# A change to a kernel

A Trainium2 kernel in raw Bass. Each change is traced through the code before it is run; then its result is given, and at the end why.

## The inputs

From the reference program:

~~~python
D_MODEL = 1024
BATCH = 1
SEQ = 256
DEPTH = 2
N_A = DEPTH // 2
N_B = DEPTH - N_A
HEAD_DIM = 64
MIX_WIDTH = D_MODEL
MEM_HEADS = 4
MEM_WIDTH = MEM_HEADS * HEAD_DIM
MEM_LEN = 256
CONV_CH = MIX_WIDTH - MEM_WIDTH
CONV_K = 3
NSA_HEADS = CONV_CH // HEAD_DIM
NSA_KV_GROUPS = 2
NSA_HPG = NSA_HEADS // NSA_KV_GROUPS
N_BRANCH = 3
NSA_Q_WIDTH = NSA_HEADS * HEAD_DIM
NSA_GATE_WIDTH = NSA_HEADS * N_BRANCH
CMP_LEN = 32
CMP_STRIDE = 16
CMP_HIDDEN = 256
SEL_BLOCK = 64
SEL_TOPK = 16
N_LOCAL_SEL = 2
WINDOW = 512
Q_BLOCK = 128
REL_BUCKETS = 32
REL_MAX_DIST = 1024
FF_DIM = 4 * D_MODEL
EPS = 1e-6
NEG = -1e30
FORCE_SCORE = 1e4
DEPTH_2 = 1
CHUNK = 64
NORM_EPS = 1e-6
RWKV_HEAD = 64
RWKV_WIDTH = D_MODEL
RWKV_HEADS = RWKV_WIDTH // RWKV_HEAD
DECAY_LORA = 64
AAA_LORA = 64
GATE_LORA = 128
RWKV_GN_EPS = 64e-5
RWKV_SPLITS = (RWKV_WIDTH, 2 * RWKV_WIDTH, 3 * RWKV_WIDTH, 3 * RWKV_WIDTH + DECAY_LORA, 3 * RWKV_WIDTH + DECAY_LORA + AAA_LORA)
SSD_WIDTH = 2 * D_MODEL
def setup_inputs(seed=0):
    out = dict(first_inputs(seed))
    for name, value in second_inputs(seed + 1).items():
        if name != "x":
            out[name + "_2"] = value
    return out
def setup_inputs(seed=0):
    import zlib
    import numpy as np
    out = dict(_drawn_inputs(seed))
    spreads = {}
    factors = {'b_q_gain': 5.214,
     'k_gain': 3.906,
     'mem_norm': 4.303,
     'mem_q_gain': 8.0,
     'mem_k_gain': 4.683,
     'b_gate_2': 3.558,
     'rwkv_w_decay_2': 4.713,
     'rwkv_k_k_2': 8.729,
     'rwkv_ln_g_2': 5.847,
     'rwkv_ln_b_2': 8.0,
     'ssd_norm_g_2': 3.428,
     'b_router_group_2': 38.469,
     'b_router_expert_2': 42.945,
     'cmp_pos': 2.811,
     'rwkv_r_k_2': 4.353,
     'ffn_norm_g_2': 4.361}
    for name, (base, spread) in spreads.items():
        noise = np.random.default_rng([zlib.crc32(name.encode()), seed]).standard_normal(out[name].shape)
        drawn = base * np.exp(spread * noise) if base else spread * noise
        out[name] = jnp.asarray(drawn.astype(out[name].dtype))
    for name, factor in factors.items():
        out[name] = (out[name] * factor).astype(out[name].dtype)
    return out
~~~

## The kernel

This version passes the check below. Parts that the changes do not touch are left out, as marked.

~~~python
from contextlib import ExitStack, contextmanager
import numpy as np
import concourse.bass as bass
from concourse import mybir
F32 = mybir.dt.float32
F32R = mybir.dt.float32r
BF16 = mybir.dt.bfloat16
I32 = mybir.dt.int32
ALU = mybir.AluOpType
ACT = mybir.ActivationFunctionType
AX = mybir.AxisListType
P = 128
S = 256
NT = S // P
D = 1024
KD = D // P
HD = 64
NEG = -1e30
EPS = 1e-6
CONV_CH = 768
NH = CONV_CH // HD
G = 2
HPG = NH // G
MW = 256
MH = MW // HD
M = 256
FF = 4096
NBK = 32
CMP_L, CMP_S = 32, 16
NC = S // CMP_S - 1
CMP_H = 256
RW = 1024
RH = RW // HD
RC = RW // P
LORA = 64
R_COLS = 3 * RW + 2 * LORA + P
SW = 2048
SH = SW // HD
SG = 4
SN = 128
XBC = SW + 2 * SG * SN
KAPPA = float(np.exp(-0.5))
GN_EPS = 64e-5
NE, NG, EPG, DE = 32, 4, 8, 512
RING = 4
SLOTS = 128
FAR = 1024.0
UC = 512
# ... lines 49 to 53 left out
def constants():
# ... lines 55 to 60 left out
    level = []
    for b in (1, 2, 4, 8, 16, 32, 64):
        blk = i // b
# ... lines 64 to 70 stand in the diff
    parts["headsel"] = np.arange(2)[None, :] == (i // HD)[:, None]
    parts["cmp_rows"] = (i[:, None] + P * np.arange(NT)[None, :]) >= CMP_L - 1
    parts["desc4"] = np.broadcast_to(4.0 - np.arange(4), (P, 4))
# ... lines 74 to 82 left out
    return np.concatenate([np.asarray(v, np.float32) for v in parts.values()], 1), at
class Chain:
    def __init__(self, eng, sem):
        self.eng, self.sem, self.n = eng, sem, 0
# ... lines 87 to 92 left out
    pe.matmul(dst, left[0], right[0], start=start, stop=False, skip_group_check=inside)
    pe.matmul(dst, left[0], right[1], start=False, stop=False, skip_group_check=inside)
    return pe.matmul(dst, left[1], right[0], start=False, stop=stop, skip_group_check=inside)
class Stream:
    def __init__(self, slots, sems):
        self.slots, self.sems = slots, sems
        self.src = []
        self.need = {}
        self.done = {}
# ... lines 102 to 104 left out
        for n, src in enumerate(self.src):
# ... lines 106 to 109 left out
        _, kc, cols = self.src[n]
# ... lines 111 to 114 left out
    def load(self, sp, n):
        src, kc, cols = self.src[n]
        before = [u for u in range(n - RING, -1, -RING) if self.src[u] is not None][:1]
        if before and before[0] in self.done:
            sp.wait_ge(*self.done[before[0]])
# ... lines 120 to 125 left out
def program(nc, a, out, at, dumps=()):
    with ExitStack() as ctx:
        seen = {}
        def sb(name, shape, dt=F32, on=None):
            seen[name] = seen.get(name, 0) + 1
            name = name if seen[name] == 1 else f"{name}_{seen[name]}"
            return (on or ctx).enter_context(nc.sbuf_tensor(name, shape, dt))
        used, cooling = [], []
        def sem(name):
            used.append(nc.alloc_semaphore(name=f"{name}_{len(seen)}_{len(used)}"))
            return used[-1]
# ... lines 137 to 149 left out
        ps = ctx.enter_context(nc.psum_tensor("ps", [P, 8, 512], F32))
# ... lines 151 to 155 left out
        def c_(name):
            lo, hi = at[name]
            return const[:, lo:hi]
        ident = c_("ident")
# ... lines 160 to 165 left out
                    def _(sp):
                        sp.dma_start(dd, t[tuple(slice(None) for _ in t.shape)]).then_inc(ds, 16)
                        sp.wait_ge(ds, 16)
        stream = Stream(slots, [ctx.enter_context(nc.semaphore(f"weights_landed_{s}")) for s in range(RING)])
# ... lines 170 to 178 left out
        def columns(w, c0, c1, rows=D):
# ... lines 180 to 218 left out
        def stage(name, n_jobs, produce, consume, on_vector=lambda j: j % 2 == 0, uses=(), loads=()):
# ... lines 220 to 236 left out
                def _(dve):
                    chain = Chain(dve, chain_v)
                    for j in range(n_jobs):
                        if on_vector(j):
                            dve.wait_ge(full, j + 1)
                            consume(dve, j, bank(j), chain, True).then_inc(free_v, 1)
                @block.scalar
                def _(act):
                    chain = Chain(act, chain_a)
                    for j in range(n_jobs):
                        if not on_vector(j):
                            act.wait_ge(full, j + 1)
                            consume(act, j, bank(j), chain, False).then_inc(free_a, 1)
# ... lines 250 to 257 left out
        def split_stage(name, units, consume, src, pair=None, depth=3, on_vector=lambda j: j % 2 == 0, loads=(),
                        act_then=None, dve_then=None):
# ... lines 260 to 382 left out
                        def empty(j):
                            if on_vector(j):
                                dve.wait_ge(full, j + 1)
                                consume(dve, j, bank(j), chain, True).then_inc(free_v, 1)
# ... lines 387 to 402 left out
        def token_products(u0, n_units, width=UC):
            return [(u0 + n, 0, [(n * NT + t, "token", 0, width, t, True, True) for t in range(NT)])
                    for n in range(n_units)]
        def copy(eng, vector, dst, src):
            return eng.tensor_copy(dst, src) if vector else eng.activation(dst, src, ACT.Copy)
        def feature_chunk(pe, u, c0, width, dst, src=None):
# ... lines 409 to 412 left out
        def token_tile(pe, u, c0, width, t, dst, src=None, first=True, last=True):
# ... lines 414 to 451 left out
        for name, _, n in gain_rows:
# ... lines 453 to 463 left out
        cmp2 = sb("cmp_w2", [P, 2, 2, HD], on=first)
        mem_kT = sb("mem_kT", [P, 2, MW // P, M], on=first)
        mem_v = sb("mem_v", [P, 2, M // P, MW], on=first)
# ... lines 467 to 471 left out
                def _(sp):
                    sp.wait_ge(x_landed, 16)
                    sp.wait_ge(bias_out, 16)
# ... lines 475 to 480 left out
                def _(pool):
                    pool.memset(rows[:, :, :], 0.0).then_inc(cleared, 1)
# ... lines 483 to 532 left out
        def norm(name, src, outs, scaled=None):
# ... lines 534 to 587 left out
        def head_norm(name, items, copies=()):
            sums, means, roots, scale = (sem(f"{name}_{s}") for s in ("squares", "means", "roots", "scale"))
            with meeting() as block:
# ... lines 591 to 598 left out
                def _(dve):
                    for n, (dst, src, sq, st, g, k) in enumerate(items):
                        dve.wait_ge(sums, n + 1)
                        dve.tensor_reduce(st[:, 0], sq, AX.X, ALU.add).then_inc(means, 1)
# ... lines 603 to 608 left out
                    for n, (dst, src, sq, st, g, k) in enumerate(items):
                        shape = list(src.shape)
                        dve.wait_ge(roots, n + 1)
                        dve.reciprocal(st[:, 0], st[:, 1]).then_inc(scale, 1)
                        dve.wait_ge(scale, at + 1)
                        dve.tensor_tensor(sq, src, st[:, 0].unsqueeze(3).broadcast_to(shape), ALU.mult)\
                            .then_inc(scale, 1)
                        dve.wait_ge(scale, at + 2)
# ... lines 617 to 619 left out
        def heads(v):
            return v.rearrange("p t (h d) -> p t h d", d=HD)
        def memory(memT):
            with ExitStack() as on:
                kv = sb("mem_kv", [P, 2, NT, 2 * MW], on=on)
# ... lines 625 to 627 left out
                def produce(pe, j, bank):
                    layer, t = divmod(j, NT)
# ... lines 630 to 640 left out
                def turn(pe, j, bank):
                    layer, pair = divmod(j, MW // P)
                    for t in range(NT):
                        mm = pe.transpose(bank[:, t * P:(t + 1) * P], kn[:, layer, t, pair * P:(pair + 1) * P], ident)
# ... lines 645 to 791 stand in the diff
                dst = x[:, t, half * UC:(half + 1) * UC]
                return eng.tensor_tensor(dst, dst, bank, ALU.add)
            split_stage(name, token_products(u0, 2), consume, src, on_vector=lambda j: True, depth=2)
        def turn_into(name, src, chunks, dst, dst0=0, scale=None):
# ... lines 796 to 806 left out
        def turn_into_pair(name, src, chunks, pair, scale=None):
            turned, led, left = sem(name + "_turned"), sem(name + "_hi"), sem(name + "_lo")
            with meeting() as block:
                @block.tensor
                def _(pe):
                    for c in range(chunks):
                        if c >= 8:
                            pe.wait_ge(left, c - 7)
                        for t in range(NT):
                            mm = pe.transpose(ps[:, c % 8, t * P:(t + 1) * P], src[:, t, c * P:(c + 1) * P], ident)
                        mm.then_inc(turned, 1)
                @block.scalar
                def _(act):
                    for c in range(chunks):
                        act.wait_ge(turned, c + 1)
                        act.activation(pair[0][:, c, :], ps[:, c % 8, 0:S], ACT.Copy, scale=scale(c) if scale else 1.0)\
                            .then_inc(led, 1)
                @block.vector
                def _(dve):
                    for c in range(chunks):
                        dve.wait_ge(led, c + 1)
                        dve.scalar_tensor_tensor(pair[1][:, c, :], ps[:, c % 8, 0:S], scale(c) if scale else 1.0,
                                                 pair[0][:, c, :].bitcast(F32), ALU.mult, ALU.subtract)\
                            .then_inc(left, 1)
# ... lines 831 to 965 left out
        def conv_layer():
            with ExitStack() as on:
# ... lines 968 to 970 left out
                cat = sb("cat", [P, KD, S], on=on)
# ... lines 972 to 981 left out
                with meeting() as block:
                    @block.vector
                    def _(dve):
# ... lines 985 to 999 left out
                                                         ALU.mult, ALU.add).then_inc(conv_step, 1)
                            n += nconv
                            dve.wait_ge(conv_step, n)
# ... lines 1003 to 1034 stand in the diff
                pair = sb("cmp_pairs", [P, 2, G, S], on=on2)
                flat = sb("cmp_flat", [P, 2, CMP_L // 2, G * NC], on=on2)
                u0 = unit["kv"]
# ... lines 1038 to 1079 left out
                stage("cmp1", 2, mlp1, lambda eng, j, bank, chain, vector:
                      eng.activation(hidden[:, j, :], bank[0:G * NC, 0:CMP_H], ACT.Gelu_apprx_tanh),
                      on_vector=lambda j: False, uses={u1: 0, u1 + 1: 1})
# ... lines 1083 to 1091 left out
                kc = sb("cmp_k", [NC, 1, G, HD], on=on2)
                dup = sb("kn_dup", [P, 2, NT, G, 2, HD], on=on2)
                cdup = sb("kc_dup", [NC, G, 2, HD], on=on2)
                def mlp2(pe, j, bank):
                    for g in range(G):
                        for k in range(2):
# ... lines 1098 to 1107 stand in the diff
                          st[0:NC, 2, :, 0:1], gain("k_gain", 0)[0:NC, :], 1.0)]
                for b in range(2):
                    src = heads(kv[:, :, 2 * b * P:(2 * b + 1) * P])
# ... lines 1111 to 1124 left out
                    return mm
                def take_keys(eng, j, bank, chain, vector):
                    if j == 2 * G:
# ... lines 1128 to 1134 stand in the diff
                dist = sb("dist_bias", [P, NH, 3 * P], on=on)
                q = sb("nsa_q", [P, NT, CONV_CH], on=on)
# ... lines 1137 to 1144 stand in the diff
                with ExitStack() as on2:
                    qn = sb("nsa_qn", [P, NT, CONV_CH], on=on2)
                    sq = sb("nsa_sq", [P, NT, CONV_CH], on=on2)
                    st = sb("nsa_st", [P, 2, NT, NH], on=on2)
                    def produce(pe, j, bank):
                        part, t = divmod(j, NT)
                        width = stream.src[u0 + part][2]
# ... lines 1152 to 1154 left out
                    def consume(eng, j, bank, chain, vector):
                        part, t = divmod(j, NT)
# ... lines 1157 to 1162 left out
                        return eng.activation(mq[:, t, :], bank[:, 0:MW], ACT.Copy)
                    stage("b_in", 3 * NT, produce, consume, on_vector=lambda j: False,
                          loads=[(dist[:, :, :], bass.AP(dist_row.tensor, 0, [[1, P], [512, NH], [1, 3 * P]]))],
# ... lines 1166 to 1196 stand in the diff
                lora = sb("rw_lora", [P, 2, S], on=on)
                v = sb("rw_v", [P, RC, S], on=on)
                r = sb("rw_r", [P, RC, S], on=on)
                k = sb("rw_kraw", [P, RC, S], on=on)
                u0 = unit["rwkv"]
                with ExitStack() as on2:
                    shifted = sb("rw_shifted", [P, 2, S + 1], on=on2)
                    raw = lambda j: (r, k, v, lora)[j // RC][:, j % RC, :]
                    def consume(eng, j, bank, chain, vector):
                        if j == 0:
                            chain(eng.memset(shifted[:, :, 0:1], 0.0))
                        sh = shifted[:, j % 2]
# ... lines 1209 to 1219 left out
                with ExitStack() as on2:
# ... lines 1221 to 1223 left out
                    sums = sb("rw_sums", [P, RC, NT, P + 1], on=on2)
# ... lines 1225 to 1228 left out
                        def _(sp):
                            sp.dma_start(w_da[0:LORA, :], a["rwkv_w_decay_2"][0]).then_inc(landed, 16)
                            sp.dma_start(w_da[LORA:P, :], a["rwkv_w_a_2"][0]).then_inc(landed, 16)
                            sp.wait_ge(landed, 32)
                        @block.scalar
                        def _(act):
                            act.activation(lora[0:LORA, 0, :], lora[0:LORA, 0, :], ACT.Tanh)
                            act.activation(lora[:, 1, :], lora[:, 1, :], ACT.Sigmoid)
                        @block.vector
                        def _(dve):
                            for c in range(RC):
                                dve.tensor_scalar(kk[:, c, :], k[:, c, :], col("k_k", c), None, ALU.mult)
# ... lines 1241 to 1253 left out
                        def _(act):
                            act.activation(flat(tmp), flat(kk), ACT.Square).then_inc(squares, 1)
                            for b in range(4):
                                act.wait_ge(lengths, b + 1)
                                act.activation(flat(tmp)[:, b * 512:(b + 1) * 512], ps[:, b], ACT.Sqrt).then_inc(roots, 1)
                        @block.tensor
                        def _(pe):
                            pe.wait_ge(squares, 1)
                            for b in range(4):
                                pe.matmul(ps[:, b], c_("headones"), flat(tmp)[:, b * 512:(b + 1) * 512],
                                          start=True, stop=True).then_inc(lengths, 1)
# ... lines 1265 to 1321 left out
                        def _(dve):
                            dve.tensor_copy(flat(kk), flat(dec))
# ... lines 1324 to 1339 left out
                def take(eng, j, bank, chain, vector):
                    if j == 8:
                        return copy(eng, vector, bonus[:, :, :], bank[:, 0:NT * RH].rearrange("p (t h) -> p t h", t=NT))
                    return copy(eng, vector, turns[j // 2][2][:, (j % 2) * 512:(j % 2 + 1) * 512], bank)
# ... lines 1344 to 1347 left out
        def rwkv_tiles(on, qr, bh, kh, v_tok, b_tok, k_tok, carry, ya):
# ... lines 1349 to 1413 left out
            def results(dve, chain, c, p, s):
                bank = lambda b: ps[:, 4 * p + b]
                four = lambda b: bank(b).rearrange("p (u n) -> p u n", u=4)
                if s == 0:
                    mask = c_("strict_incl").unsqueeze(1).broadcast_to([P, NT, 2 * P])
                    for n, dst in enumerate((ac, bd)):
                        for hp in range(2):
                            last = dve.tensor_tensor(dst[:, p, 2 * hp:2 * hp + 2, :],
# ... lines 1422 to 1453 left out
                def _(pe):
                    for n, (c, p, s) in enumerate(order):
                        if n >= 2:
                            pe.wait_ge(taken, n - 1)
                        products(pe, c, p, s).then_inc(made, 1)
# ... lines 1459 to 1483 left out
                    def _(sp):
                        sp.dma_start(w_g[:, :], a["rwkv_w_g_2"][0]).then_inc(landed, 16)
                        sp.dma_start(ln[:, 0, :], everywhere(a["rwkv_ln_g_2"], RW)).then_inc(landed, 16)
                        sp.dma_start(ln[:, 1, :], everywhere(a["rwkv_ln_b_2"], RW)).then_inc(landed, 16)
# ... lines 1488 to 1762 left out
        def project(name, u0, src, dst, parts=1, pair=None, depth=3, loads=()):
# ... lines 1764 to 1832 left out
                    def _(act):
                        act.wait_ge(asked, 1)
                        act.activation(t4[:, :, :], t4[:, :, :], ACT.Exp).then_inc(acted, 1)
                        act.wait_ge(asked, 2)
                        act.activation(pr[:, :, :], pr[:, :, :], ACT.Exp).then_inc(acted, 1)
# ... lines 1838 to 1897 left out
                    def _(act):
                        act.wait_ge(split, 1)
                        act.activation(h_tok[0][:, :, :], scaled[:, :, :], ACT.Copy).then_inc(split, 1)
                        act.wait_ge(split, 3)
                        act.activation(h_tok[1][:, :, :], scaled[:, :, :], ACT.Copy).then_inc(split, 1)
# ... lines 1903 to 1932 left out
                    def _(sp):
                        sp.wait_ge(taken, 3)
                        sp.dma_start(gate_row, rows[:, :, :]).then_inc(stored, 16)
                        sp.wait_ge(stored, 16)
# ... lines 1937 to 2340 left out
            mem = sb("mem", [P, NT, D], on=on)
            hb = sb("dist_rows", [NH, 512], on=on)
            with ExitStack() as on2:
                rows = sb("rows", [P, 3, P], on=on2)
# ... lines 2345 to 2414 left out
~~~

## The check

Each version is built for the chip and then run in the instruction-level simulator with its race detector on. The run must end, and the outputs must be finite and agree with the reference within bounds. A version can fail by a data race, a semaphore race, a deadlock, NaN or inf, wrong values, a read of memory that it has not written, or a refusal by the build. The simulator fills memory that was never written with NaN and refuses most reads of bytes that still belong to an earlier tile.

## Change 1, to the kernel above

~~~diff
--- before.py
+++ after.py
@@ -64,7 +64,7 @@
         lower = (blk[:, None] // 2 == blk[None, :] // 2) & (blk[:, None] % 2 == 1) & (blk[None, :] % 2 == 0)
         level.append(lower.T if b == 1 else lower)
     parts["levels"] = np.concatenate(level, 1)
-    y = 255 - np.arange(512)
+    y = np.arange(512) - 255
     hot = np.zeros((P, 512))
     hot[np.where(y >= 0, bucket_of(y), NBK), np.arange(512)] = 1
     parts["hot"] = hot
@@ -645,147 +645,198 @@
                     return mm
                 stage("mem_turn", 2 * MW // P, turn,
                       lambda eng, j, bank, chain, vector: copy(eng, vector, mem_kT[:, j // 2, j % 2, :], bank[:, 0:M]))
-        def attention(name, groups, sums):
-            items = []
-            for g, grp in enumerate(groups):
-                for h0 in range(0, len(grp["heads"]), grp["per"]):
-                    hs = grp["heads"][h0:h0 + grp["per"]]
-                    items.append((g, h0, hs, h0 + grp["per"] >= len(grp["heads"])))
+        def attention(name, items, cat, cT=None):
             n = len(items)
-            logits, top, probs, turned, turned_taken, given, combined = \
-                (sem(f"{name}_{s}") for s in ("logits", "top", "probs", "turned", "turned_taken", "given", "combined"))
-            chain_sem = sem(name + "_chain")
-            exps = [0]
-            for g, h0, hs, last in items:
-                exps.append(exps[-1] + len(hs))
+            scored, added, topped, exped, scaled, turned, taken, given, emptied, chain_sem = \
+                (sem(f"{name}_{s}") for s in ("scored", "added", "topped", "exped", "scaled", "turned", "taken",
+                                              "given", "emptied", "chain"))
+            emptied_before, given_after, added_after = [0] * (n + 1), [0] * (n + 1), [0] * (n + 1)
+            for i, it in enumerate(items):
+                emptied_before[i + 1] = emptied_before[i] + len(it["empty"])
+                given_after[i + 1] = given_after[i] + bool(it["values"])
+                added_after[i + 1] = added_after[i] + (it["kind"] != "mem")
+            small = any(it["kind"] == "c" for it in items)
             with ExitStack() as on:
-                nmax = sb(name + "_nmax", [P, 2, 4], on=on)
-                probs_sb = sb(name + "_probs", [P, 2, 512], on=on)
-                pT = sb(name + "_pT", [P, 2, 4 * P], on=on)
-                coef = sb(name + "_coef", [P, 2, 12], on=on)
-                part = sb(name + "_part", [P, CONV_CH], on=on)
-                def bank_l(i):
-                    return ps[:, i % 2]
-                def bank_t(i):
-                    return ps[:, 2 + i % 2]
-                def bank_o(g):
-                    return ps[:, 4 + 2 * (g % 2):6 + 2 * (g % 2)].rearrange("p b n -> p (b n)")
+                probs = sb(name + "_probs", [P, 2, 2 * 512], on=on)
+                pT = sb(name + "_pT", [P, 2, 8 * P], on=on)
+                top = sb(name + "_top", [P, 2, 2 * NH], on=on)
+                sums = sb(name + "_sums", [P, 2, 2 * NH], on=on)
+                coef = sb(name + "_coef", [P, 2, 2 * NH], on=on)
+                if small:
+                    padded = sb(name + "_padded", [P, NT, NH, 32], on=on)
+                    logit = sb(name + "_logit", [P, NH * NC], on=on)
+                def logits_of(i):
+                    return ps[:, 2 * (i % 2):2 * (i % 2) + 2]
+                def turn_banks():
+                    return ps[:, 4:6].rearrange("p b c -> p (b c)")
+                def out_bank(o):
+                    return ps[:, 6 + o]
+                def segments(buf, i):
+                    it = items[i]
+                    return buf[:, i % 2, 0:2 * it["per"]]
+                def packed(i):
+                    it = items[i]
+                    return probs[:, i % 2, 0:2 * it["per"] * it["keys"]]
                 with meeting() as block:
                     @block.tensor
                     def _(pe):
                         def scores(i):
-                            g, h0, hs, last = items[i]
-                            grp = groups[g]
-                            nk = sum(grp["keys"])
+                            it = items[i]
                             if i >= 2:
-                                pe.wait_ge(probs, exps[i - 1])
-                            for n_h, h in enumerate(hs):
-                                dst = bank_l(i)[:, n_h * nk:(n_h + 1) * nk]
-                                bias = grp["bias"](h) if grp["bias"] else None
-                                mm = pe.matmul(dst, grp["q"](h), grp["k"](h), start=True, stop=bias is None)
-                                if bias is not None:
-                                    mm = pe.matmul(dst, c_("flip"), bias, start=False, stop=True)
-                            mm.then_inc(logits, 1)
+                                if items[i - 2]["kind"] == "mem":
+                                    pe.wait_ge(exped, i - 1)
+                                else:
+                                    pe.wait_ge(added, added_after[i - 1])
+                            for parity, c0, width, left, right in it["scores"]:
+                                mm = pe.matmul(logits_of(i)[:, parity, c0:c0 + width], left, right, start=True, stop=True)
+                            mm.then_inc(scored, 1)
                         def turn(i):
-                            g, h0, hs, last = items[i]
-                            grp = groups[g]
-                            nk = sum(grp["keys"])
-                            pe.wait_ge(probs, exps[i + 1])
-                            if i >= 2:
-                                pe.wait_ge(turned_taken, i - 1)
-                            b = 0
-                            for n_h in range(len(hs)):
-                                k0 = 0
-                                for w in grp["keys"]:
-                                    lo = n_h * nk + k0
-                                    mm = pe.transpose(bank_t(i)[0:w, b * P:(b + 1) * P],
-                                                      probs_sb[:, i % 2, lo:lo + w], ident)
-                                    k0 += w
-                                    b += 1
+                            it = items[i]
+                            pe.wait_ge(scaled, i + 1)
+                            if i:
+                                pe.wait_ge(taken, i)
+                            if it["kind"] == "c":
+                                src = padded[:, it["t"]].rearrange("p h w -> p (h w)")
+                                blocks = NH // 4
+                            else:
+                                src, blocks = packed(i), 8
+                            for b in range(blocks):
+                                mm = pe.transpose(turn_banks()[:, b * P:(b + 1) * P], src[:, b * P:(b + 1) * P], ident)
                             mm.then_inc(turned, 1)
                         def values(i):
-                            g, h0, hs, last = items[i]
-                            grp = groups[g]
-                            pe.wait_ge(turned_taken, i + 1)
-                            if h0 == 0 and g >= 2:
-                                pe.wait_ge(combined, g - 1)
-                            b = 0
-                            for n_h, h in enumerate(hs):
-                                at_h = h * HD
-                                for kt, w in enumerate(grp["keys"]):
-                                    mm = pe.matmul(bank_o(g)[:, at_h:at_h + HD], pT[0:w, i % 2, b * P:(b + 1) * P],
-                                                   grp["v"](h, kt), start=(kt == 0), stop=(kt == len(grp["keys"]) - 1))
-                                    b += 1
+                            it = items[i]
+                            if not it["values"]:
+                                return
+                            pe.wait_ge(taken, i + 1)
+                            if emptied_before[i]:
+                                pe.wait_ge(emptied, emptied_before[i])
+                            for chunk, parity, v, (where, b), begin, end in it["values"]:
+                                dst = out_bank(chunk // 4)[parity * HD:(parity + 1) * HD, (chunk % 4) * P:(chunk % 4 + 1) * P]
+                                p_t = cT[:, it["t"], b * P:(b + 1) * P] if where == "c" else pT[:, i % 2, b * P:(b + 1) * P]
+                                mm = pe.matmul(dst, v, p_t, start=begin, stop=end)
                             mm.then_inc(given, 1)
-                        scores(0)
+                        for i in range(min(2, n)):
+                            scores(i)
                         for i in range(n):
-                            if i + 1 < n:
-                                scores(i + 1)
                             turn(i)
-                            if i:
-                                values(i - 1)
-                        values(n - 1)
+                            if i + 2 < n:
+                                scores(i + 2)
+                            values(i)
                     @block.vector
                     def _(dve):
                         chain = Chain(dve, chain_sem)
                         def maxima(i):
-                            g, h0, hs, last = items[i]
-                            nk = sum(groups[g]["keys"])
-                            dve.wait_ge(logits, i + 1)
+                            it = items[i]
+                            w = it["per"] * it["keys"]
+                            dve.wait_ge(scored, i + 1)
                             if i >= 2:
-                                dve.wait_ge(probs, exps[i - 1])
-                            dve.tensor_reduce(nmax[:, i % 2, 0:len(hs)],
-                                              bank_l(i)[:, 0:len(hs) * nk].rearrange("p (h k) -> p h k", k=nk),
-                                              AX.X, ALU.max, negate=True).then_inc(top, 1)
+                                dve.wait_ge(turned, i - 1)
+                            if it["kind"] == "c":
+                                l4 = logit[:, :].rearrange("p (a k c) -> p a k c", a=2, c=NC)
+                                dve.tensor_tensor(l4, logits_of(i)[:, :, 0:w].rearrange("p a (k c) -> p a k c", c=NC),
+                                                  it["bias"], ALU.add).then_inc(added, 1)
+                                dve.wait_ge(added, added_after[i + 1])
+                                l3 = logit[:, :].rearrange("p (h c) -> p h c", c=NC)
+                                chain(dve.tensor_reduce(segments(top, i), l3, AX.X, ALU.max))
+                                dve.tensor_tensor(l3, l3, segments(top, i).unsqueeze(2).broadcast_to([P, NH, NC]),
+                                                  ALU.subtract).then_inc(topped, 1)
+                                return
+                            if it["kind"] == "mem":
+                                dve.tensor_reduce(segments(top, i).rearrange("p (a k) -> p a k", a=2),
+                                                  logits_of(i).rearrange("p a (k c) -> p a k c", c=it["keys"]),
+                                                  AX.X, ALU.max, negate=True).then_inc(topped, 1)
+                                return
+                            for parity in range(2):
+                                for k in range(it["per"] // 2):
+                                    lo = k * 2 * it["keys"]
+                                    last = dve.tensor_tensor(
+                                        packed(i)[:, parity * w + lo:parity * w + lo + 2 * it["keys"]]
+                                        .rearrange("p (b c) -> p b c", b=2),
+                                        logits_of(i)[:, parity, lo:lo + 2 * it["keys"]].rearrange("p (b c) -> p b c", b=2),
+                                        it["bias"](parity, k).unsqueeze(1).broadcast_to([P, 2, it["keys"]]), ALU.add)
+                            last.then_inc(added, 1)
+                            dve.wait_ge(added, added_after[i + 1])
+                            dve.tensor_reduce(segments(top, i), packed(i).rearrange("p (s c) -> p s c", c=it["keys"]),
+                                              AX.X, ALU.max, negate=True).then_inc(topped, 1)
+                        def scale(i):
+                            it = items[i]
+                            dve.wait_ge(exped, i + 1)
+                            total, k = segments(sums, i), segments(coef, i)
+                            if it["kind"] == "c":
+                                mine = padded[:, it["t"], :, 0:NC]
+                                chain(dve.tensor_reduce(total, mine, AX.X, ALU.add))
+                            chain(dve.reciprocal(k, total))
+                            for of in it["factors"]:
+                                kv = k.rearrange("p (a k b) -> p a k b", a=2, b=2) if it["kind"] == "sw" else k
+                                chain(dve.tensor_tensor(kv, kv, of, ALU.mult))
+                            if it["kind"] == "c":
+                                dve.tensor_tensor(mine, mine, k.unsqueeze(2).broadcast_to([P, NH, NC]), ALU.mult)\
+                                    .then_inc(scaled, 1)
+                                return
+                            v = packed(i).rearrange("p (s c) -> p s c", c=it["keys"])
+                            dve.tensor_tensor(v, v, k.unsqueeze(2).broadcast_to([P, 2 * it["per"], it["keys"]]), ALU.mult)\
+                                .then_inc(scaled, 1)
                         def take(i):
-                            g, h0, hs, last = items[i]
-                            w, nb = max(groups[g]["keys"]), len(hs) * len(groups[g]["keys"])
+                            it = items[i]
+                            if it["taker"] != "vector":
+                                return
                             dve.wait_ge(turned, i + 1)
+                            if i >= 2 and given_after[i - 1]:
+                                dve.wait_ge(given, given_after[i - 1])
+                            dst = cT[:, it["t"], :] if it["kind"] == "c" else pT[:, i % 2, :]
+                            dve.tensor_copy(dst, turn_banks()[:, 0:dst.shape[1]]).then_inc(taken, 1)
+                        if small:
+                            dve.memset(padded[:, :, :, :], 0.0)
+                        for i in range(n + 1):
+                            if i < n:
+                                maxima(i)
+                            if i:
+                                scale(i - 1)
+                                take(i - 1)
+                    @block.scalar
+                    def _(act):
+                        def exps(i):
+                            it = items[i]
+                            act.wait_ge(topped, i + 1)
+                            if it["kind"] == "c":
+                                act.activation(padded[:, it["t"], :, 0:NC].rearrange("p (k a) c -> p a k c", a=2),
+                                               logit[:, :].rearrange("p (a k c) -> p a k c", a=2, c=NC), ACT.Exp)\
+                                    .then_inc(exped, 1)
+                                return
                             if i >= 2:
-                                dve.wait_ge(given, i - 1)
-                            dve.tensor_copy(pT[0:w, i % 2, 0:nb * P], bank_t(i)[0:w, 0:nb * P])\
-                                .then_inc(turned_taken, 1)
-                        def combine(g, i):
-                            grp = groups[g]
-                            nh = len(grp["heads"])
-                            dve.wait_ge(probs, exps[i + 1])
-                            k = coef[:, g % 2, 0:nh]
-                            chain(dve.reciprocal(k, sums[:, grp["slot"], 0:nh]))
-                            for m in grp["factors"]:
-                                chain(dve.tensor_tensor(k, k, m, ALU.mult))
-                            dve.wait_ge(given, i + 1)
-                            o = bank_o(g)[:, 0:nh * HD].rearrange("p (h d) -> p h d", d=HD)
-                            kb = k.unsqueeze(2).broadcast_to([P, nh, HD])
-                            dst = grp["out"]
-                            if grp["add"]:
-                                pv = part[:, 0:nh * HD].rearrange("p (h d) -> p h d", d=HD)
-                                chain(dve.tensor_tensor(pv, o, kb, ALU.mult))
-                                if g:
-                                    dve.wait_ge(combined, g)
-                                dve.tensor_tensor(dst, dst, pv, ALU.add).then_inc(combined, 1)
-                            else:
-                                dve.tensor_tensor(dst, o, kb, ALU.mult).then_inc(combined, 1)
+                                act.wait_ge(turned, i - 1)
+                            for s in range(2 * it["per"]):
+                                lo = s * it["keys"]
+                                src = packed(i)[:, lo:lo + it["keys"]]
+                                if it["kind"] == "mem":
+                                    parity, k = divmod(s, it["per"])
+                                    src = logits_of(i)[:, parity, k * it["keys"]:(k + 1) * it["keys"]]
+                                last = act.activation(packed(i)[:, lo:lo + it["keys"]], src, ACT.Exp,
+                                                      bias=segments(top, i)[:, s:s + 1],
+                                                      accum_out=segments(sums, i)[:, s:s + 1])
+                            last.then_inc(exped, 1)
+                        def take(i):
+                            it = items[i]
+                            if it["taker"] == "vector":
+                                return
+                            act.wait_ge(turned, i + 1)
+                            if i >= 2 and given_after[i - 1]:
+                                act.wait_ge(given, given_after[i - 1])
+                            act.activation(pT[:, i % 2, :], turn_banks(), ACT.Copy).then_inc(taken, 1)
+                        def empty(i):
+                            it = items[i]
+                            for o, c0, c1 in it["empty"]:
+                                act.wait_ge(given, given_after[i + 1])
+                                act.activation(cat[:, 4 * o + c0:4 * o + c1, it["t"] * P:(it["t"] + 1) * P],
+                                               out_bank(o)[:, c0 * P:c1 * P].rearrange("p (k s) -> p k s", s=P), ACT.Copy)\
+                                    .then_inc(emptied, 1)
                         for i in range(n + 2):
                             if i < n:
-                                maxima(i)
+                                exps(i)
                             if 1 <= i <= n:
                                 take(i - 1)
-                            if i >= 2 and items[i - 2][3]:
-                                combine(items[i - 2][0], i - 2)
-                    @block.scalar
-                    def _(act):
-                        for i in range(n):
-                            g, h0, hs, last = items[i]
-                            nk = sum(groups[g]["keys"])
-                            act.wait_ge(top, i + 1)
                             if i >= 2:
-                                act.wait_ge(turned, i - 1)
-                            for n_h, h in enumerate(hs):
-                                act.activation(probs_sb[:, i % 2, n_h * nk:(n_h + 1) * nk],
-                                               bank_l(i)[:, n_h * nk:(n_h + 1) * nk], ACT.Exp,
-                                               bias=nmax[:, i % 2, n_h:n_h + 1],
-                                               accum_out=sums[:, groups[g]["slot"], h:h + 1])\
-                                    .then_inc(probs, 1)
+                                empty(i - 2)
         def add_projection(name, u0, src):
             def consume(eng, j, bank, chain, vector):
                 half, t = divmod(j, NT)
@@ -1003,32 +1054,34 @@
                         dve.tensor_tensor(cat[:, 0:nconv, :], gb, gu, ALU.mult)
                 memory_attention(0, q, cat, nconv)
                 add_projection("out0", unit["out0"], cat)
-        def memory_attention(layer, q, cat, chunk0, more=None, more_norms=(), gates=None):
+        def memory_queries(layer, q, qT):
             with ExitStack() as on:
                 qn = sb("mq_n", [P, NT, MW], on=on)
                 sq = sb("mq_sq", [P, NT, MW], on=on)
                 st = sb("mq_st", [P, 2, NT, MH], on=on)
-                qT = sb("mq_T", [P, MW // P, S], on=on)
-                ym = sb("ym", [P, NT, MW], on=on)
-                sums = sb("mq_sums", [P, NT, MH], on=on)
                 head_norm(f"mq{layer}", [([heads(qn)], heads(q), heads(sq), st,
                                           gain("mem_q_gain", layer * HD), HD ** -0.5)])
                 turn_into(f"mq_turn{layer}", qn, MW // P, qT)
-                groups = []
-                for t in range(NT):
-                    groups.append(dict(
-                        heads=[0, 2, 1, 3], per=2, keys=[P, P], bias=None, slot=t, factors=[], add=False,
-                        q=lambda h, t=t: qT[(h % 2) * HD:(h % 2 + 1) * HD, h // 2, t * P:(t + 1) * P],
-                        k=lambda h: mem_kT[(h % 2) * HD:(h % 2 + 1) * HD, layer, h // 2, :],
-                        v=lambda h, kt: mem_v[:, layer, kt, h * HD:(h + 1) * HD],
-                        out=ym[:, t, :].rearrange("p (h d) -> p h d", d=HD)))
-                attention(f"mem_attn{layer}", groups, sums)
-                turn_into(f"ym_turn{layer}", ym, MW // P, cat, chunk0)
+        def memory_item(layer, t, qT, chunk0, empty):
+            rows = lambda parity: slice(parity * HD, (parity + 1) * HD)
+            return dict(
+                kind="mem", t=t, per=2, keys=M, factors=[], taker="scalar",
+                scores=[(a_, k * M, M, qT[rows(a_), k, t * P:(t + 1) * P], mem_kT[rows(a_), layer, k, :])
+                        for k in range(2) for a_ in range(2)],
+                values=[(chunk0 + k, a_, mem_v[:, layer, kt, (2 * k + a_) * HD:(2 * k + a_ + 1) * HD],
+                         ("p", a_ * 4 + k * 2 + kt), kt == 0, kt == NT - 1)
+                        for k in range(2) for kt in range(NT) for a_ in range(2)],
+                empty=empty)
+        def memory_attention(layer, q, cat, chunk0):
+            with ExitStack() as on:
+                qT = sb("mq_T", [P, MW // P, S], on=on)
+                memory_queries(layer, q, qT)
+                attention(f"mem_attn{layer}", [memory_item(layer, t, qT, chunk0, [(1, 2, 4)]) for t in range(NT)], cat)
         def shared_buffers(on):
             return dict(
-                kT={b: sb(f"{b}_kT", [P, G, S], on=on) for b in ("s", "w")},
+                kT=sb("sw_kT", [P, G, 2, S], on=on),
                 v={b: sb(f"{b}_v", [P, NT, G * HD], on=on) for b in ("s", "w")},
-                kcT=sb("c_kT", [P, G, NC], on=on), vc=sb("c_v", [NC, G, HD], on=on))
+                kcT=sb("c_kT", [P, G, NC], on=on), vc=sb("c_v", [P, G, 4, HD], on=on))
         def shared_kv(sh, hkv):
             with ExitStack() as on2:
                 kv = sb("kv_rest", [P, NT, 4 * G * HD], on=on2)
@@ -1098,10 +1151,15 @@
                             mm = pe.matmul(bank[0:NC, g * HD:(g + 1) * HD], hiddenT[:, j, k, g * NC:(g + 1) * NC],
                                            cmp2[:, j, k, :], start=(k == 0), stop=(k == 1))
                     return mm
-                stage("cmp2", 2, mlp2, lambda eng, j, bank, chain, vector:
-                      eng.tensor_copy(kc[:, 0] if j == 0 else sh["vc"][:, :, :],
-                                      bank[0:NC, 0:G * HD].rearrange("p (g d) -> p g d", g=G)),
-                      on_vector=lambda j: True)
+                def take2(eng, j, bank, chain, vector):
+                    made = bank[0:NC, 0:G * HD].rearrange("p (g d) -> p g d", g=G)
+                    if j == 0:
+                        chain(eng.memset(sh["vc"][:, :, :, :], 0.0))
+                        return eng.tensor_copy(kc[:, 0], made)
+                    for i in range(4):
+                        last = eng.tensor_copy(sh["vc"][32 * i:32 * i + NC, :, i, :], made)
+                    return last
+                stage("cmp2", 2, mlp2, take2, on_vector=lambda j: True)
                 sq = sb("kn_sq", [P, 3, NT, G, HD], on=on2)
                 st = sb("kn_st", [P, 3, 2, NT, G], on=on2)
                 items = [([cdup[:, :, w].unsqueeze(1) for w in range(2)], kc[:, :, :, :], sq[0:NC, 2, 0:1],
@@ -1128,7 +1186,7 @@
                         return copy(eng, vector, sh["kcT"][:, :, :],
                                     bank[:, 0:G * P].rearrange("p (g n) -> p g n", g=G)[:, :, 0:NC])
                     b, g = divmod(j, G)
-                    return copy(eng, vector, sh["kT"]["sw"[b]][:, g, :], bank[:, 0:S])
+                    return copy(eng, vector, sh["kT"][:, g, b, :], bank[:, 0:S])
                 stage("kn_turn", 2 * G + 1, turn_keys, take_keys)
         def nsa_layer(sh):
             with ExitStack() as on:
@@ -1137,8 +1195,6 @@
                 gates = sb("nsa_gates", [P, NT, NH, 3], on=on)
                 mq = sb("nsa_mq", [P, NT, MW], on=on)
                 qT = sb("nsa_qT", [P, NH // 2, S], on=on)
-                y = sb("nsa_y", [P, NT, CONV_CH], on=on)
-                sums = sb("nsa_sums", [P, 3 * NT, NH], on=on)
                 cat = sb("cat", [P, KD, S], on=on)
                 u0 = unit["b_in"]
                 rest = CONV_CH - UC
@@ -1166,31 +1222,52 @@
                           uses={u0 + i: i * NT + 1 for i in range(3)})
                     head_norm("nsa_q", [([heads(qn)], heads(q), heads(sq), st, gain("q_gain"), HD ** -0.5)])
                     turn_into("nsa_qturn", qn, NH // 2, qT)
-                groups = []
+                mqT = sb("mq_T", [P, MW // P, S], on=on)
+                memory_queries(1, mq, mqT)
+                cT = sb("nsa_cT", [P, NT, NH // 4 * P], on=on)
+                rows = lambda parity: slice(parity * HD, (parity + 1) * HD)
+                queries = lambda t, h: qT[rows(h % 2), h // 2, t * P:(t + 1) * P]
+                falling = lambda top, n, step=1: slice(top, top - n * step if top - n * step >= 0 else None, -step)
+                by_parity = lambda v: v.rearrange("p (k a) c -> p a k c", a=2)
+                items = []
                 for t in range(NT):
-                    yt = y[:, t, :].rearrange("p (h d) -> p h d", d=HD)
-                    x0 = P * (1 - t)
-                    for n, b in enumerate(("c", "s", "w")):
-                        grp = dict(
-                            heads=[*range(0, NH, 2), *range(1, NH, 2)], slot=t * 3 + n, out=yt, add=n > 0,
-                            q=lambda h, t=t: qT[(h % 2) * HD:(h % 2 + 1) * HD, h // 2, t * P:(t + 1) * P],
-                            factors=[gates[:, t, :, n]])
-                        if b == "c":
-                            grp["factors"].append(c_("cmp_rows")[:, t:t + 1].broadcast_to([P, NH]))
-                            grp.update(per=3, keys=[NC],
-                                       k=lambda h: sh["kcT"][(h % 2) * HD:(h % 2 + 1) * HD, h // HPG, :],
-                                       v=lambda h, kt: sh["vc"][:, h // HPG, :],
-                                       bias=lambda h, x0=x0: dist[:, h, x0 + CMP_L - 1:x0 + CMP_L + (NC - 1) * CMP_S:CMP_S])
-                        else:
-                            nk = (t + 1) * P
-                            grp.update(per=3 - t, keys=[P] * (t + 1),
-                                       k=lambda h, b=b, nk=nk: sh["kT"][b][(h % 2) * HD:(h % 2 + 1) * HD, h // HPG, 0:nk],
-                                       v=lambda h, kt, b=b: sh["v"][b][:, kt, (h // HPG) * HD:(h // HPG + 1) * HD],
-                                       bias=lambda h, x0=x0, nk=nk: dist[:, h, x0:x0 + nk])
-                        groups.append(grp)
-                attention("nsa", groups, sums)
-                turn_into("nsa_yturn", y, CONV_CH // P, cat)
-                memory_attention(1, mq, cat, CONV_CH // P)
+                    x0 = 255 + t * P - (CMP_L - 1)
+                    items.append(dict(
+                        kind="c", t=t, per=NH // 2, keys=NC, taker="vector", empty=[], values=[],
+                        scores=[(a_, k * NC, NC, queries(t, 2 * k + a_), sh["kcT"][rows(a_), (2 * k) // HPG, :])
+                                for k in range(NH // 2) for a_ in range(2)],
+                        bias=by_parity(dist[:, :, falling(x0, NC, CMP_S)]),
+                        factors=[gates[:, t, :, 0], c_("cmp_rows")[:, t:t + 1].broadcast_to([P, NH])]))
+                for t in range(NT):
+                    nk = (t + 1) * P
+                    pairs = NT - t
+                    items.append(memory_item(1, t, mqT, CONV_CH // P, []))
+                    for k0 in range(0, NH // 2, pairs):
+                        blocks = 4 // pairs
+                        values = []
+                        for k in range(pairs):
+                            chunk = k0 + k
+                            g = 2 * chunk // HPG
+                            for a_ in range(2):
+                                h = 2 * chunk + a_
+                                values.append((chunk, a_, sh["vc"][:, g, h % 4, :], ("c", h // 4), True, False))
+                            for n_b, b in enumerate(("s", "w")):
+                                for kt in range(t + 1):
+                                    for a_ in range(2):
+                                        values.append((chunk, a_, sh["v"][b][:, kt, g * HD:(g + 1) * HD],
+                                                       ("p", a_ * 4 + k * blocks + n_b * (t + 1) + kt), False,
+                                                       n_b == 1 and kt == t))
+                        done = k0 + pairs
+                        items.append(dict(
+                            kind="sw", t=t, per=2 * pairs, keys=nk, taker="scalar" if t else "vector", values=values,
+                            scores=[(a_, k * 2 * nk, 2 * nk, queries(t, 2 * (k0 + k) + a_),
+                                     sh["kT"][rows(a_), 2 * (k0 + k) // HPG, :, 0:nk])
+                                    for k in range(pairs) for a_ in range(2)],
+                            bias=lambda parity, k, k0=k0, t=t, nk=nk:
+                                dist[:, 2 * (k0 + k) + parity, falling(255 + t * P, nk)],
+                            factors=[by_parity(gates[:, t, 2 * k0:2 * (k0 + pairs), 1:3])],
+                            empty=[(0, 0, 4)] * (done == 4) + [(1, 0, 4)] * (done == NH // 2)))
+                attention("nsa", items, cat, cT)
                 add_projection("out1", unit["out1"], cat)
         def rwkv(ya):
             with ExitStack() as on:
~~~

### Trace

1. Hunks in order.
   - `y = np.arange(512) - 255` reverses the distance axis of `hot`, and so of the 512-wide `dist_row`.
   - `attention` is rewritten over `items`: PSUM banks 0-3 logits, 4-5 transposes, 6-7 outputs. SBUF holds `probs`, `pT`, `top`, `sums`, `coef`, each with 2 slots, plus `padded` and `logit` when a "c" item exists. There are ten semaphores.
   - `memory_attention` is split into `memory_queries` and `memory_item`, and writes `cat` directly.
   - `shared_buffers`: one `sw_kT [P, G, 2, S]`, and `vc` becomes `[P, G, 4, HD]`.
   - `take2` fills `vc` block-diagonally; `take_keys` writes the new `kT`.
   - `nsa_layer` drops `y` and `sums`, adds `mqT` and `cT`, and builds 13 items.

2. Distance axis. Row entry j now means distance j-255, and the printed load makes `dist[p, h, x]` row entry p+x. Query 128t+p against key c needs x = 255+128t-c.
   `falling(255 + t * P, nk)` gives 255..128 for t=0 and 383..128 for t=1; p+x peaks at 510, inside 512. For compressed keys, top is 224+128t with step 16. At t=0, 224-240 is negative, so the stop is None and the slice is 224..0, 15 entries. At t=1, `slice(352, 112, -16)` is 352..128, also 15. The indices agree; that the builder accepts a negative step is not shown.

3. Compressed values. `padded` places head h at columns 32h, so transpose block b carries heads 4b..4b+3 at partitions 32(h%4)+c. `take2` memsets all of `vc` through `chain`, then writes `vc[32*i:32*i+NC, :, i, :]` for i=0..3. The `values` entry pairs `vc[:, g, h % 4, :]` with block `h // 4`, and every other row is zero. Rows and blocks match. All of `padded` is memset on VectorE before `topped` can reach 1, so its padding is written before any read.

4. Block numbering of `pT`. For "sw" at t=0, per=4 and keys=128: parity a starts at 512a, pair k at 256k, branch at 128n, hence block 4a+2k+n. At t=1, per=2 and keys=256 give 4a+2n+kt. Both equal `a_ * 4 + k * blocks + n_b * (t + 1) + kt`. "mem" gives 4a+2k+kt, also equal.

5. PSUM groups. Could a `start=True` break an open sum? The PSUM page of the Trainium skill says it clears bits over a bank times the written quadrants, leaving data. Parities 0 and 1 write partitions 0-63 and 64-127, hence different quadrants. Within a parity, chunk k ends (`n_b == 1 and kt == t`) before chunk k+1 begins. Finished sums in bank 7 (memory chunks 6 and 7) survive the later starts of chunks 4 and 5. In `scores`, row tile `rows(a_)` writes only logits bank a_, so two row tiles do not share a bank.

6. PE waits. The 13 items are c0, c1, mem0, three sw of t=0, mem1, six sw of t=1. `scores(2)` reuses banks 0-1 and waits `added >= 1`; `scores(4)` follows a memory item and waits `exped >= 3`; `scores(12)` waits `added_after[11]` = 9. `turn(i)` waits `scaled >= i + 1` and `taken >= i`. `values(6)` waits `emptied >= 2`, after items 4 and 5 are evacuated.
   `taken` is incremented by VectorE and ScalarE. Can the wait be met by the wrong one? `take(i)` needs `turned >= i + 1`, and `turn(i)` needs `taken >= i`, so the increments are strictly sequential.

7. Deadlock. VectorE runs `maxima(i)`, `scale(i-1)`, `take(i-1)`; ScalarE runs `exps(i)`, `take(i-1)`, `empty(i-2)`. Trip 0: `maxima(0)` needs `scored >= 1`. Trip 1: `maxima(1)` needs `scored >= 2`, issued up front; `scale(0)` needs `exped >= 1`, which needs only `topped >= 1`. Middle trip 6: `maxima(6)` needs `scores(6)`, issued after `turn(4)`, which needs `scale(4)`, done on VectorE's trip 5. Last: `take(12)` on ScalarE needs `turn(12)`, which follows `values(11)`, whose `taken` and `emptied` counts come from earlier ScalarE trips. No cycle.

8. Two-slot buffers. `maxima(i)` and `exps(i)` wait `turned >= i - 1` for i>=2; `turned` at i-1 implies `scaled` at i-1 and therefore `exped` at i-1, so `probs`, `top`, `sums` of slot i%2 are free. `pT` waits `given_after[i-1]`, covering values through item i-2.

9. The single-slot buffer. `logit = sb(name + "_logit", [P, NH * NC], on=on)` has no slot index, and items 0 and 1 are both "c", because the first `for t in range(NT)` appends both before any other. Is item 0's read finished before item 1's write?
   - ScalarE, `exps(0)`: `act.wait_ge(topped, 1)`, then `act.activation(padded..., logit[:, :]..., ACT.Exp)` and `exped` +1.
   - VectorE, `maxima(0)`: adds into `logit`, reduces, subtracts in place, `topped` becomes 1.
   - VectorE next runs `maxima(1)`, since trip 1 puts `maxima(1)` before `scale(0)`. Its only wait before the write is `dve.wait_ge(scored, 2)`; the `if i >= 2` wait is skipped. It then writes all 180 columns of `logit`.

10. Could `scored >= 2` carry the order? `scores(0)` and `scores(1)` run with no wait, since `if i >= 2` skips both, so `scored` can be 2 before `topped` is 1. `added` and `chain_sem` are VectorE's own. The wait that would order it, `exped >= 1`, stands in `scale(0)`, behind the write. The architecture page says engines run in parallel and synchronize only through semaphores, so `exps(0)` reading and `maxima(1)` writing `logit` are unordered. This write-after-read conflict exists on every schedule.

11. The memory-only call in `conv_layer` comes earlier: two "mem" items, `small` false, so no `logit`. `empty` (1, 2, 4) moves chunks 6-7, and `values(1)` waits `emptied >= 1`. It is clean.

12. Remaining places. The SBUF total with the growth in `nsa_layer` (`cT`, `mqT`, larger `probs` and `pT`, against the removed `y` and `part`) cannot be worked out from the printed lines. The `[64, 2, nk]` moving operand has 2·nk elements, matching the output width of at most 512.

13. Weighing. Indices, PSUM groups and semaphore counts hold. The fault is `logit`, shared by two consecutive items with no wait on `exped`; the race detector should meet it at the second "c" item. A build objection to the negative step or the moving operand's shape is only possible. Corrupted probabilities for the first token tile would follow the race, not precede it. Forecast: a data race on `logit` between VectorE and ScalarE.

Verdict before the run: it fails with a data race (chance of passing: 4 in 100).

### Result

The version failed with a data race.

~~~text
RaceCondition: Single-core race (core 0)
WRITE(nsa_logit) without proper synchronization with prior op READ(nsa_logit) which is Activation instruction #192, but this WRITE is only synchronized with Activation instructions through #191.
Prior Instruction I-3468 : ACT Activation wait:S[nsa_topped_78_2]>=1 out=[dt.float32@nsa_padded_set:[[768, 128], [32, 2], [64, 6], [1, 15]]] in=[dt.float32@nsa_logit_set:[[180, 128], [1, 180]], 0, 1, 0] func=ActivationFunctionType.Exp  update:S[nsa_exped_78_3]++1
Current Instruction I-3300 : DVE TensorTensor wait:S[nsa_scored_78_0]>=2 out=[dt.float32@nsa_logit_set:[[180, 128], [1, 180]]] in=[dt.float32@ps_set+1024:[[4096, 128], [512, 2], [1, 90]], dt.float32@dist_bias_set+352:[[4608, 128], [384, 2], [768, 6], [-16, 15]]] op=AluOpType.add  update:S[nsa_added_78_1]++1
~~~

## Trying a fix

Step 9 found it: activation #192 is `exps(0)`, still reading `nsa_logit`, and I-3300 is the add of `maxima(1)`, ordered only by `scored` >= 2. VectorE has to wait for the previous item's `exped` before refilling the single `logit`; a second slot would cost SBUF.

~~~diff
--- before.py
+++ after.py
@@ -733,4 +733,6 @@
                                 dve.wait_ge(turned, i - 1)
                             if it["kind"] == "c":
+                                if i:
+                                    dve.wait_ge(exped, i)
                                 l4 = logit[:, :].rearrange("p (a k c) -> p a k c", a=2, c=NC)
                                 dve.tensor_tensor(l4, logits_of(i)[:, :, 0:w].rearrange("p a (k c) -> p a k c", c=NC),
~~~

With `exped` >= 1 before the second "c" add, `exps(0)` has finished reading `logit`. That activation needs only `topped` >= 1, which `maxima(0)` already gave, so no cycle arises, and no space or count changes. The build accepted the negative steps, as the message prints -16. The remaining risk is a later fault, a race or wrong values in the "sw" items, that this early race hid; the recounted slots and banks make it modest. Chance of passing: 84 in 100.

The patched version passed the check.

The run confirms that waiting for `exped` closes the reported race, and that no second fault stood behind it in the check; the patched version was not run on a chip. The patch cures the fault and keeps the change whole. It gives up one overlap: the second "c" item's bias add can no longer run beside `exps(0)`. In the printed `attention` no other SBUF buffer lacks a slot or token-tile index.

## Why change 1 failed

A write must be ordered after another engine's earlier read of the same bytes; the rule comes from the code and the message. Before the change no such buffer existed: ScalarE's Exp read the logits from two alternating PSUM banks, and `scores(i)` waited on `probs` before refilling one.

A chip would be exposed too: the architecture page of the Trainium skill calls unsynchronized access to the same memory a real hazard.

The trace in hindsight. The forecast was right. Steps 9 and 10 decided it, and they hold: the single `logit`, trip 1 placing `maxima(1)` before `scale(0)`, and `scored` reaching 2 without ScalarE.

Recounted: 13 items, `scores(12)` waiting for 9, `emptied >= 2` before `values(6)`, 12 × 15 = 180 columns, and fifteen entries from 352 down to 128.

Three doubts are settled for the check. The negative step appears in the message as `[-16, 15]`. The `[64, 2, nk]` operand of step 12 and the SBUF total that it left open stand unchanged in the patched version, which passed.

To carry over. When a two-slot pipeline gains a scratch buffer without a slot index, check whether two consecutive items use it, and whether some wait, direct or through other semaphores, orders the next item's write after the other engine's last read.
